# Modulated token-mixing block followed by a sixteen-expert routed feed-forward layer

A Trainium2 kernel in Tile, and a series of changes to it. Each change is traced through the code, then its result is given.

The kernel runs most of its weight products through `run_items`: a typical item loads a raw weight tile on the SP queue, splits it on ScalarE and VectorE into high and low `F32R` parts, and later multiplies them on TensorE, with up to `split_ahead` split items waiting. Callbacks in an item's `after` list run just before the next item's product. In the expert phase, expert `e` keeps its sums in banks 0–3 or 4–7 by parity, and the order of items is `gu[e]`, four items of `gu[e + 1]`, `dn[e]`, then the rest of `gu[e + 1]`. Single-slot tags hold the gathered rows (`G`), the turned rows (`xh0` to `xl1`), the gated rows (`glr`) and their turned parts (`glp`). Tile orders conflicting accesses, and a slot passes to the next tile of its tag only after the last access to the tile that holds it.

## The inputs

The reference program's inputs, by name, type and shape:

~~~text
x: float32 [1, 512, 2048]
c: float32 [1, 2048]
w_ada: float32 [1, 2048, 12288]
b_ada: float32 [1, 12288]
norm_mix: float32 [1, 2048]
norm_moe: float32 [1, 2048]
w_in: float32 [1, 2048, 4104]
b_forget: float32 [1, 8]
w_pool: float32 [1, 4, 256, 256]
pool_scale: float32 [1, 1024]
w_branch: float32 [1, 2, 1024, 2048]
w_gate: float32 [1, 2048, 4096]
b_gate: float32 [1, 4096]
w_out: float32 [1, 2048, 2048]
w_router: float32 [2048, 16]
b_router: float32 [16]
w_exp_gate: float32 [1, 16, 2048, 1024]
w_exp_up: float32 [1, 16, 2048, 1024]
w_exp_down: float32 [1, 16, 1024, 2048]
norm_final: float32 [2048]
~~~

## The kernel

This version passes the check below. Parts that the changes do not touch are left out, as marked.

~~~python
import math
from contextlib import ExitStack
import concourse.bass as bass
import concourse.tile as tile
from concourse import mybir
from concourse._compat import with_exitstack
from concourse.masks import make_identity
F32 = mybir.dt.float32
F32R = mybir.dt.float32r
BF16 = mybir.dt.bfloat16
I32 = mybir.dt.int32
AF = mybir.ActivationFunctionType
ALU = mybir.AluOpType
AX = mybir.AxisListType
PSUM = bass.MemoryType.PSUM
P = 128
D = 2048
T = 512
NB = T // P
KD = D // P
H = 8
E = 16
FE = 1024
IN_W = 4104
MOD_W = 6 * D
EPS = 1e-6
BIG = 1e30
class Raw:
    def __init__(self, load, users):
        self.load, self.users, self.tile = load, users, None
class Item:
    def __init__(self, raw=None, split=None, mm=None):
        self.raw, self.split, self.mm, self.before, self.now, self.after = raw, split, mm, [], [], []
def run_items(items, bufs, split_ahead, held=0):
    n = len(items)
    nl = 0
    waiting, late = [], []
    def products():
        while late:
            late.pop(0)()
        it = waiting.pop(0)
        for f in it.before:
            f()
        it.mm()
        for f in it.now:
            f()
        late.extend(it.after)
    for it in items:
        while nl < n:
            r = items[nl].raw
            if r is not None and r.tile is None:
                if held >= bufs:
                    break
                r.tile = r.load()
                held += 1
            nl += 1
        if it.split:
            it.split()
        if it.raw is not None:
            it.raw.users -= 1
            held -= it.raw.users == 0
        if it.mm:
            waiting.append(it)
            if len(waiting) > split_ahead:
                products()
    while waiting:
        products()
    while late:
        late.pop(0)()
class Banks:
    def __init__(self, tiles):
        self.tiles = tiles
    def __getitem__(self, index):
        rows, cols = index
        start = cols.start or 0
        stop = 512 * len(self.tiles) if cols.stop is None else cols.stop
        n = start // 512
        assert start < stop <= 512 * (n + 1)
        return self.tiles[n][rows, start - 512 * n:stop - 512 * n]
@with_exitstack
def trunk_kernel(ctx: ExitStack, tc: tile.TileContext, x, c, w_ada, b_ada, norm_mix, norm_moe, w_in,
# ... lines 82 to 95 left out
    glob = ctx.enter_context(tc.tile_pool(name="glob", bufs=1, side="left"))
    ident = glob.tile([P, P], F32, name="ident")
    make_identity(nc, ident)
    ones = glob.tile([P, P], F32, name="ones")
    dve.memset(ones, 1.0)
    epst = glob.tile([P, 1], F32, name="epst")
    dve.memset(epst, EPS)
    vT = glob.tile([P, 88], F32, name="vT")
    bT = glob.tile([P, 96], F32, name="bT")
    modT = glob.tile([P, 96], F32, name="modT")
    cact = glob.tile([P, KD], F32, name="cact")
    aT = glob.tile([P, KD], F32, name="aT")
    aM = glob.tile([P, KD], F32, name="aM")
    rstd = glob.tile([P, NB], F32, name="rstd")
    ssq2 = glob.tile([P, NB * 8], F32, name="ssq2")
    wr = glob.tile([P, KD, E], F32, name="wr")
    act.dma_start(wr, w_router.rearrange("(k p) e -> p k e", p=P))
    cntw = glob.tile([P, 64], F32, name="cntw")
# ... lines 114 to 118 left out
    brow = glob.tile([P, E], F32, name="brow")
    act.dma_start(brow, bass.AP(tensor=b_router.tensor, offset=b_router.offset, ap=[[0, P], [1, E]]))
    prio = glob.tile([P, 4], F32, name="prio")
    gp.iota(prio, pattern=[[-1, 4]], base=4, channel_multiplier=0, allow_small_or_imprecise_dtypes=True)
    prev = glob.tile([P, 4], F32, name="prev")
    gp.iota(prev, pattern=[[1, 4]], base=-1, channel_multiplier=0, allow_small_or_imprecise_dtypes=True)
    before = glob.tile([P, 16], F32, name="before")
    gp.iota(before, pattern=[[-1, 4], [1, 4]], base=0, channel_multiplier=0, allow_small_or_imprecise_dtypes=True)
    dve.tensor_scalar(before, before, 0.5, None, op0=ALU.is_gt)
    tokid = glob.tile([P, NB], F32, name="tokid")
    gp.iota(tokid, pattern=[[P, NB]], base=-T, channel_multiplier=1, allow_small_or_imprecise_dtypes=True)
    slot1 = glob.tile([P, P], F32, name="slot1")
    gp.iota(slot1, pattern=[[1, P]], base=1, channel_multiplier=0, allow_small_or_imprecise_dtypes=True)
    onesb = glob.tile([P, P], BF16, name="onesb")
    dve.memset(onesb, 1.0)
    striu = glob.tile([P, P], BF16, name="striu")
    gp.memset(striu, 1.0)
    gp.affine_select(striu, striu, pattern=[[1, P]], compare_op=ALU.is_gt, fill=0.0, base=0, channel_multiplier=-1)
    cst = glob.tile([P, E], F32, name="cst")
# ... lines 138 to 142 left out
    hpool = h_stack.enter_context(tc.tile_pool(name="hpool", bufs=1, side="left"))
    hh = hpool.tile([P, KD, T], F32R, name="hh")
    hl = hpool.tile([P, KD, T], F32R, name="hl")
    ring = {}
    def open_ring(name, raws, splits):
        if ring:
            ring.pop("stack").close()
        stack = ctx.enter_context(ExitStack())
        ring["pool"] = stack.enter_context(tc.tile_pool(name=name, bufs=1, side="left", reuse_waits="tile"))
        ring.update(stack=stack, raws=raws, splits=splits)
    open_ring("ringA", 4, 3)
    ps_stack = ctx.enter_context(ExitStack())
    psB = ps_stack.enter_context(tc.tile_pool(name="psB", bufs=1, space=PSUM))
    def bank(i):
        return psB.tile([P, 512], F32, name=f"bank{i}", tag=f"bank{i}")
    def pair(i):
        return Banks([bank(2 * i), bank(2 * i + 1)])
    def raw_tile():
        return ring["pool"].tile([P, 2048], F32, name="raw", tag="raw", bufs=ring["raws"])
    def split_tiles(raw, n):
        hi = ring["pool"].tile([P, 1024], F32R, name="whi", tag="whi", bufs=ring["splits"])
        lo = ring["pool"].tile([P, 1024], F32R, name="wlo", tag="wlo", bufs=ring["splits"])
# ... lines 165 to 167 left out
    def mm3(o, whi, wlo, xhi, xlo, first, last):
        pe.matmul(o, lhsT=whi, rhs=xhi, start=first, stop=False)
        pe.matmul(o, lhsT=whi, rhs=xlo, start=False, stop=False)
        pe.matmul(o, lhsT=wlo, rhs=xhi, start=False, stop=last)
    a_stack = ExitStack()
    apool = a_stack.enter_context(tc.tile_pool(name="apool", bufs=1, side="right"))
    v1 = apool.tile([88, P], F32, name="v1")
    v2 = apool.tile([96, P], F32, name="v2")
# ... lines 176 to 187 left out
    xt = [apool.tile([P, D], F32, name=f"xt{b}") for b in range(NB)]
    xnT = apool.tile([P, KD, T], F32, name="xnT")
    sq = apool.tile([P, 1024], F32, name="sq")
    ssq = apool.tile([P, 2 * NB], F32, name="ssq")
# ... lines 192 to 199 left out
    tmp4 = apool.tile([P, NB], F32, name="tmp4")
# ... lines 201 to 217 left out
    GW = 256
    KP = 15
    adacc, adraw = {}, {}
    st = {}
    def ada_a_item(g, q):
        def load():
            r = raw_tile()
            rv = r.rearrange("p (k s c) -> p k s c", k=4, s=2)
            for s in range(2):
                sp.dma_start(rv[:, :, s, :],
                             wada[q * 512:(q + 1) * 512, s * D + g * GW:s * D + (g + 1) * GW].rearrange(
                                 "(k p) c -> p k c", p=P))
            return r
        raw = Raw(load, 1)
        def split():
            r = raw.tile.rearrange("p (k m) -> p k m", k=4)
            if q == 0:
                adacc[g] = apool.tile([P, 512], F32, name="adacc", tag="adacc", bufs=2)
            a = adacc[g]
            for kk in range(4):
                k = 4 * q + kk
                s = cact[:, k:k + 1]
                if k >= KP:
                    adraw[k] = r[:, kk]
                    continue
                if k == 0 and g == 0:
                    dve.tensor_scalar(a, r[:, kk], s, None, op0=ALU.mult)
                elif k == 0:
                    act.activation(a, r[:, kk], AF.Copy, scale=s)
                else:
                    dve.scalar_tensor_tensor(a, r[:, kk], s, a, op0=ALU.mult, op1=ALU.add)
        return Item(raw, split, None)
    def ada_a_fin1(g):
        def split():
            if g == 0:
                st["accp"] = [pair(3)]
            misc = st["accp"][-1].tiles[1]
            a = adacc.pop(g)
            k0 = 2 * g
            for s in range(2):
                for kk in range(2):
                    i = 2 * s + kk
                    cols = slice(s * GW + kk * P, s * GW + (kk + 1) * P)
                    for k in range(KP, KD):
                        pe.matmul(misc[:, i:i + 1], lhsT=adraw[k][:, cols], rhs=cact[:, k:k + 1],
                                  start=k == KP, stop=False)
                    pe.matmul(misc[:, i:i + 1], lhsT=a[:, cols], rhs=ones[:, 0:1], start=False, stop=True)
            for s in range(2):
                dve.tensor_add(modT[:, 16 * s + k0:16 * s + k0 + 2], misc[:, 2 * s:2 * s + 2],
                               bT[:, 16 * s + k0:16 * s + k0 + 2])
            dve.scalar_tensor_tensor(aT[:, k0:k0 + 2], scaleA[:, k0:k0 + 2], 1.0, nmixT[:, k0:k0 + 2],
                                     op0=ALU.add, op1=ALU.mult)
            for k in (k0, k0 + 1):
                h32[k] = apool.tile([P, T], F32, name="h32", tag="h32", bufs=2)
                act.activation(hh[:, k, :], xnT[:, k, :], AF.Identity, bias=shiftA[:, k:k + 1],
                               scale=aT[:, k:k + 1])
                act.activation(h32[k], xnT[:, k, :], AF.Identity, bias=shiftA[:, k:k + 1],
                               scale=aT[:, k:k + 1])
        return Item(None, split, None)
    h32 = {}
    def ada_a_fin2(g):
        def split():
            for k in (2 * g, 2 * g + 1):
                dve.tensor_tensor(hl[:, k, :], h32.pop(k), hh[:, k, :].bitcast(F32), ALU.subtract)
        return Item(None, split, None)
    FIRST = [(0, 0), (1, 0), (0, 1), (1, 1), (0, 2), (1, 2), (0, 3)]
    def win_a_items(g):
        def load():
            r = raw_tile()
            rows = win[g * 256:(g + 1) * 256, :].rearrange("(k p) c -> p k c", p=P)
            r2 = r.rearrange("p (k c) -> p k c", k=2)
            sp.dma_start(r2[:, :, 0:512], rows[:, :, 1024:1536])
            sp.dma_start(r2[:, :, 512:896], rows[:, :, 2048:2432])
            return r
# ... lines 292 to 295 left out
            def split():
                cell["w"] = split_tiles(raw.tile[:, kk * 1024:(kk + 1) * 1024], 896)
# ... lines 298 to 310 left out
    for g in range(7):
        a_items += [ada_a_item(g, 0)]
        if g > 1:
            a_items += [wa[g - 2][0]]
        a_items += [ada_a_item(g, 1)]
        if g > 1:
            a_items += [wa[g - 2][2]]
        if g > 0:
            a_items += [ada_a_fin1(g - 1)]
        if g > 1:
            a_items += [wa[g - 2][1], wa[g - 2][3]]
        a_items += [ada_a_item(g, 2)]
        if g > 0:
            a_items += [ada_a_fin2(g - 1)]
        a_items += [ada_a_item(g, 3)]
    a_items += [wa[5][0], ada_a_item(7, 0), ada_a_fin1(6), wa[5][2], wa[5][1], wa[5][3], ada_a_item(7, 1),
                ada_a_fin2(6), wa[6][0], wa[6][2], wa[6][1], wa[6][3], ada_a_item(7, 2), wa[7][0], wa[7][2],
                ada_a_item(7, 3), ada_a_fin1(7), ada_a_fin2(7), wa[7][1], wa[7][3]]
    run_items(a_items, ring["raws"], ring["splits"] - 1)
    a_stack.close()
    open_ring("ringB", 3, 2)
    RB, LSB = 3, 1
    am_stack = ctx.enter_context(ExitStack())
    ampool = am_stack.enter_context(tc.tile_pool(name="ampool", bufs=1, side="right", reuse_waits="tile"))
    bh = ampool.tile([P, H, T], F32R, name="bh")
    bl = ampool.tile([P, H, T], F32R, name="bl")
    fpool = am_stack.enter_context(tc.tile_pool(name="fpool", bufs=1, side="right", reuse_waits="tile"))
    fa = fpool.tile([P, 8192], F32, name="fa")
# ... lines 339 to 344 left out
    triones = fa[:, 6784:7296]
    merged = fa.rearrange("p (n t) -> p n t", n=KD)
    UP = 16
    UW = T + UP
    fb = fpool.tile([P, 4 * 2 * UW], F32, name="fb")
    uall = fb.rearrange("p (g j t) -> p g j t", g=4, j=2)
    ft_stack = ctx.enter_context(ExitStack())
    ftpool = ft_stack.enter_context(tc.tile_pool(name="ftpool", bufs=1, side="left", reuse_waits="tile"))
    ft2 = ftpool.tile([40, T], F32R, name="ft2")
    nsel = ftpool.tile([40, H, P], F32R, name="nsel")
    cmask = ftpool.tile([P, P], BF16, name="cmask")
    identb = ftpool.tile([P, P], BF16, name="identb")
# ... lines 357 to 370 left out
    def qk_slot(h, isk):
        o = (2 * (h % 4) + isk) * T
        return fb[:, o:o + T]
# ... lines 374 to 379 left out
    def next_pair():
        i = rot["ids"][rot["i"] % len(rot["ids"])]
        rot["i"] += 1
        return pair(i)
    def feature_major(ps, k, hi, lo, ws, mh, ml, nk):
        for j in range(2):
            for kk in range(4):
                js = slice(ws[kk] + j * P, ws[kk] + (j + 1) * P)
                mm3(ps.tiles[j], hi[:, js], lo[:, js], mh[:, k + kk, :], ml[:, k + kk, :], k + kk == 0,
                    k + kk == nk - 1)
    def token_major(ps, k, hi, lo, ws, mh, ml, nk):
        for b in range(NB):
            o, bs = ps.tiles[b // 2][:, (b % 2) * 256:(b % 2) * 256 + 256], slice(b * P, (b + 1) * P)
            for kk in range(4):
# ... lines 394 to 398 left out
                pe.matmul(o, lhsT=sl, rhs=hi[:, js], start=False, stop=k + kk == nk - 1, skip_group_check=True)
    def pair_items(w, col0, mh, ml, post, nk=KD, products=feature_major):
        items, cell = [], {}
        for q in range(nk // 8):
            def load(q=q):
                r = raw_tile()
                sp.dma_start(r.rearrange("p (k c) -> p k c", c=256),
                             w[q * 1024:(q + 1) * 1024, col0:col0 + 256].rearrange("(k p) c -> p k c", p=P))
                return r
            raw = Raw(load, 2)
            for hf in range(2):
                def split(raw=raw, hf=hf, q=q):
                    cell[q, hf] = split_tiles(raw.tile[:, hf * 1024:(hf + 1) * 1024], 1024)
# ... lines 412 to 419 left out
    def v_items():
        items = []
        for cg in range(3):
            cell = {}
            c0 = 3072 + 344 * cg
            for q in range(4):
                def load(q=q, c0=c0):
                    r = raw_tile()
                    sp.dma_start(r[:, 0:4 * 344].rearrange("p (k c) -> p k c", c=344),
                                 win[q * 512:(q + 1) * 512, c0:c0 + 344].rearrange("(k p) c -> p k c", p=P))
                    return r
                raw = Raw(load, 2)
                for hf in range(2):
                    def split(raw=raw, hf=hf, q=q, cell=cell):
                        cell[q, hf] = split_tiles(raw.tile[:, hf * 688:(hf + 1) * 688], 688)
# ... lines 435 to 471 left out
    POFF = [1152, 896, 512, 0]
# ... lines 473 to 493 left out
    TOFF = [0, 512, 1024, 896]
# ... lines 495 to 521 left out
    def k3_items():
        out_, cell = [], {}
        def load():
            r = raw_tile()
            sp.dma_start(r.rearrange("p (k c) -> p k c", c=P),
                         win[:, 2048 + 384:2048 + 512].rearrange("(k p) c -> p k c", p=P))
            return r
        raw = Raw(load, 2)
        for hf in range(2):
            def split(hf=hf):
                cell[hf] = split_tiles(raw.tile[:, hf * 1024:(hf + 1) * 1024], 1024)
# ... lines 533 to 543 left out
    def put_two(h, isk):
        def post(ps):
            for j in range(2):
                put_qk(h + j, isk, ps[:, j * T:(j + 1) * T])
        return post
# ... lines 549 to 568 left out
        def scratch(lv):
            o = 6080 + (lv % 2) * 2 * UW
            return fa[:, o:o + 2 * UW].rearrange("p (j t) -> p j t", j=2)
# ... lines 572 to 583 left out
    def pool_items():
        def load():
            r = raw_tile()
            sp.dma_start(r.rearrange("p (q c) -> p q c", c=256),
                         w_pool.rearrange("l g (k p) c -> p (l g k) c", p=P))
            return r
        raw = Raw(load, 4)
        def item(g):
            def split():
                ps = pair(2 + g % 2)
                wp = raw.tile.rearrange("p (g k c) -> p g k c", g=4, k=2)
                for j in range(2):
                    for k in range(2):
                        pe.matmul(ps[:, j * T:(j + 1) * T], lhsT=wp[:, g, k, j * P:(j + 1) * P],
                                  rhs=uall[:, g, k, UP:], start=k == 0, stop=k == 1)
                for j in range(2):
                    o, n = ps[:, j * T:(j + 1) * T], 2 * g + j
                    act.activation(bh[:, n, :], o, AF.Copy, scale=pscT[:, n:n + 1])
                    dve.scalar_tensor_tensor(bl[:, n, :], o, pscT[:, n:n + 1], bh[:, n, :].bitcast(F32),
                                             op0=ALU.mult, op1=ALU.subtract)
# ... lines 604 to 607 left out
    def open_g():
        ft_stack.close()
        gp_["pool"] = g_stack.enter_context(tc.tile_pool(name="gpool", bufs=1, side="left", reuse_waits="tile"))
    def ada_b_items(vi, hf):
        cell, out_ = {}, []
        c0 = vi * D + hf * 1024
        for q in range(8):
            def load(q=q):
                r = raw_tile()
                sp.dma_start(r.rearrange("p (k c) -> p k c", k=2),
                             wada[q * 256:(q + 1) * 256, c0:c0 + 1024].rearrange("(k p) c -> p k c", p=P))
                return r
            raw = Raw(load, 1)
            def split(q=q, raw=raw):
                if q == 0:
                    cell["a"] = gp_["pool"].tile([P, 1024], F32, name="acc", tag="acc", bufs=2)
                for kk in range(2):
                    k = 2 * q + kk
                    r, s = raw.tile[:, kk * 1024:(kk + 1) * 1024], cact[:, k:k + 1]
                    if k == 0:
                        dve.tensor_scalar(cell["a"], r, s, None, op0=ALU.mult)
                    else:
                        dve.scalar_tensor_tensor(cell["a"], r, s, cell["a"], op0=ALU.mult, op1=ALU.add)
# ... lines 631 to 642 left out
    def mod_rows():
        ps = bank(6)
        rows = gp_["pool"].tile([P, 1024], F32, name="acc", tag="acc", bufs=2)[0:KD, 0:512]
# ... lines 646 to 649 left out
    def branch_items(br, p):
        cell = {}
        def gate_post(ps):
            cell["g"] = g = gp_["pool"].tile([P, 2 * T], F32, name="gS", tag="gS", bufs=2)
# ... lines 654 to 666 left out
    def split_merged(n):
        act.activation(hh[:, n, :], merged[:, n, :], AF.Copy)
        dve.tensor_tensor(hl[:, n, :], merged[:, n, :], hh[:, n, :].bitcast(F32), ALU.subtract)
# ... lines 670 to 707 left out
    def open_b3():
        am_stack.close()
        g_stack.close()
        b3["pool"] = b3_stack.enter_context(tc.tile_pool(name="b3pool", bufs=1, side="left", reuse_waits="tile"))
        rot.update(ids=[0, 1], i=0)
        lg_pair["t"] = pair(3)
        c_["pool"] = c_stack.enter_context(tc.tile_pool(name="cpool", bufs=1, side="right", reuse_waits="tile"))
        c_["sh"] = c_["pool"].tile([P, D], F32, name="shrow")
        c_["gm"] = c_["pool"].tile([P, D], F32, name="gmrow")
# ... lines 717 to 719 left out
    def shift_logits():
        w3 = b3["pool"].tile([P, KD, E], F32, name="wshift")
        dve.tensor_tensor(w3, wr, shiftM[:, :, None].to_broadcast([P, KD, E]), ALU.mult)
        wsum = b3["pool"].tile([P, E], F32, name="wsum")
        dve.tensor_reduce(wsum, w3.rearrange("p k e -> p e k"), axis=AX.X, op=ALU.add)
        b3["wsum"] = wsum
    def shift_sum():
        pe.matmul(lg_pair["t"][:, 0:E], lhsT=ones, rhs=b3["wsum"], start=True, stop=True)
        dve.tensor_copy(cst, lg_pair["t"][:, 0:E])
    def b3_tile(name, n=1024):
        return b3["pool"].tile([P, n], F32, name=name, tag=name, bufs=1)
    def out_items(p):
# ... lines 732 to 762 left out
        def logits():
            lg = lg_pair["t"][:, 512:512 + NB * E]
            for j in range(2):
                k = 2 * p + j
                for b in range(NB):
                    pe.matmul(lg[:, b * E:(b + 1) * E], lhsT=cell["zT"][:, j * T + b * P:j * T + (b + 1) * P],
                              rhs=wr[:, k, :], start=k == 0 and b == 0, stop=k == KD - 1,
                              skip_group_check=True)
        it = pair_items(wout, p * 256, hh, hl, post, products=token_major)
        return it, x_load, z_turn, logits
    outs = [out_items(p) for p in range(8)]
    b3_items = []
    for p in range(8):
        it = outs[p][0]
        if p == 0:
            gates[-1].after += [open_b3, outs[0][1]]
        else:
            it[1].after.append(outs[p - 1][2])
            it[2].after.append(outs[p - 1][3])
            it[1].after.append(outs[p][1])
        b3_items += it
    b3_items[0].after.append(shift_logits)
    b3_items[2].after.append(shift_sum)
    NCR, LSC, LEAD = 8, 2, 4
    wg3 = w_exp_gate.rearrange("l e k f -> (l e) k f")
    wu3 = w_exp_up.rearrange("l e k f -> (l e) k f")
    wd3 = w_exp_down.rearrange("l e f d -> (l e) f d")
    def craw_tile():
        return c_["pool"].tile([P, 2048], F32, name="craw", tag="craw", bufs=NCR)
    def c_tile(name, shape, dt=F32, bufs=1):
        return c_["left"].tile(shape, dt, name=name, tag=name, bufs=bufs)
    def x_parts(e):
        return [c_tile(f"{n}{e % 2}", [P, KD, P], F32R) for n in ("xh", "xl")]
    def x_rows(n, i):
        return c_tile(f"{n}{i}", [P, KD, P], F32R).rearrange("p k s -> p (k s)").bitcast(F32)
    def g_rows():
        t = c_tile("glr", [P, 2 * FE])
        return t[:, 0:FE], t[:, FE:]
    def g_parts():
        t = c_tile("glp", [P, 2, 8, P], F32R)
        return t[:, 0], t[:, 1]
    def w_parts(i):
        return [c_tile(f"{n}{i}", [P, 2048], F32R) for n in ("chi", "clo")]
    c_["splits"] = 0
    def csplit(raw, pieces=1, eng=dve):
        hi, lo = w_parts(c_["splits"] % (LSC + 1))
        c_["splits"] += 1
        n = 2048 // pieces
        for o in range(0, 2048, n):
            act.activation(hi[:, o:o + n], raw[:, o:o + n], AF.Copy)
            eng.tensor_tensor(lo[:, o:o + n], raw[:, o:o + n], hi[:, o:o + n].bitcast(F32), ALU.subtract)
        return hi, lo
    xs, gs, sets = {}, {}, {}
    def cset(e):
        return Banks([bank(4 * (e % 2) + n) for n in range(4)])
    def rows3(ps, sh, sl, hi, lo, first, last, order=(0, 1, 2, 3)):
        parts = [(sh, hi), (sh, lo), (sl, hi)]
        steps = [(n, i) for n in order for i in range(3)] if last else [(n, i) for i in range(3) for n in order]
        for n, i in steps:
            rows, w = parts[i]
            pe.matmul(ps.tiles[n], lhsT=rows, rhs=w[:, n * 512:(n + 1) * 512], start=first and i == 0,
                      stop=last and i == 2)
    def gu_item(e, k):
        cell = {}
        def load():
            r = craw_tile()
            sp.dma_start(r[:, 0:FE], wg3[e, k * P:(k + 1) * P, :])
            sp.dma_start(r[:, FE:], wu3[e, k * P:(k + 1) * P, :])
            return r
        raw = Raw(load, 1)
        def split():
            cell["w"] = csplit(raw.tile, eng=gp if e == 0 and k == 0 else dve)
        def mm():
            if k == 0:
                sets[e] = cset(e)
            xh, xl = xs[e]
            rows3(sets[e], xh[:, k, :], xl[:, k, :], *cell.pop("w"), k == 0, k == KD - 1, (0, 2, 1, 3))
        return Item(raw, split, mm)
    def d_item(e, k):
        cell = {}
        def load():
            r = craw_tile()
            sp.dma_start(r, wd3[e, k * P:(k + 1) * P, :])
            return r
        raw = Raw(load, 1)
        def split():
            cell["w"] = csplit(raw.tile, 2 if e == E - 1 and k > 5 else 1)
        def mm():
            if k == 0:
                sets[e] = cset(e)
            gh, gl = gs[e]
            rows3(sets[e], gh[:, k, :], gl[:, k, :], *cell.pop("w"), k == 0, k == 7)
        return Item(raw, split, mm)
    def slot_rows(tensor, e, to):
        gp.indirect_dma_start(out=to, out_offset=None, in_=tensor[:],
                              in_offset=bass.IndirectOffsetOnAxis(ap=r_["dest"][:, e:e + 1], axis=0),
                              bounds_check=T - 1, oob_is_err=False)
    def gather(e):
        g = xs[e] = c_tile("G", [P, D]) if e else xs[0]
        slot_rows(zrows, e, g)
    def prep_rows(e, g, q):
        qs = slice(q * 512, (q + 1) * 512)
        dve.scalar_tensor_tensor(g[:, qs], g[:, qs], r_["tab"][:, e, 0:1], c_["sh"][:, qs], op0=ALU.mult, op1=ALU.add)
    turns = {}
    def prep_turn(e, q):
        if q == 0:
            xh, xl = x_parts(e)
            turns[e] = xs[e], cset(max(e, 1))
            xs[e] = (xh, xl)
        (g, ps), (xh, xl) = turns[e], xs[e]
        qs = slice(q * 512, (q + 1) * 512)
        fh, fl = (t.rearrange("p k s -> p (k s)")[:, qs] for t in (xh, xl))
        for k in range(4 * q, 4 * q + 4):
            pe.transpose(ps[:, k * P:(k + 1) * P], g[:, k * P:(k + 1) * P], ident)
        act.activation(fh, ps.tiles[q], AF.Copy)
        dve.tensor_tensor(fl, ps.tiles[q], fh.bitcast(F32), ALU.subtract)
    def glu(e):
        s1, s2 = g_rows()
        for q in range(2):
            qs = slice(q * 512, (q + 1) * 512)
            act.activation(s1[:, qs], sets[e].tiles[q], AF.Silu)
            dve.tensor_mul(s2[:, qs], sets[e].tiles[2 + q], s1[:, qs])
        gs[e] = s2
    def glu_turn(e):
        ps, g = cset(e), gs[e]
        gh, gl = g_parts()
        gs[e] = (gh, gl)
        fh, fl = gh.rearrange("p k s -> p (k s)"), gl.rearrange("p k s -> p (k s)")
        for q in range(2):
            qs = slice(q * 512, (q + 1) * 512)
            for k in range(4 * q, 4 * q + 4):
                pe.transpose(ps[:, k * P:(k + 1) * P], g[:, k * P:(k + 1) * P], ident)
            act.activation(fh[:, qs], ps.tiles[q], AF.Copy)
            dve.tensor_tensor(fl[:, qs], ps.tiles[q], fh[:, qs].bitcast(F32), ALU.subtract)
# ... lines 897 to 908 left out
    def norm_load(b):
        fin[b] = t = c_tile("y", [P, D]) if b == 2 else x_rows(*{0: ("xh", 0), 1: ("xl", 0), 3: ("xl", 1)}[b])
        sp.dma_start(t, acc[b * P:(b + 1) * P, :])
    def norm_square(b):
        if b == 0:
            fin["ssq"] = c_tile("ns", [P, 2 * NB])
        for q in range(2):
            act.activation(g_rows()[0], fin[b][:, q * FE:(q + 1) * FE], AF.Square,
                           accum_out=fin["ssq"][:, 2 * b + q:2 * b + q + 1])
        gp.tensor_mul(fin[b], fin[b], c_["nf"])
    def norm_rstd(b0, b1):
        s1, r, t1 = (c_tile(n, [P, b1 - b0], F32, 2) for n in ("n1", "nr", "nt"))
        dve.tensor_reduce(s1, fin["ssq"].rearrange("p (b q) -> p b q", q=2)[:, b0:b1], axis=AX.X, op=ALU.add)
        newton_rstd(r, s1, t1)
        for b in range(b0, b1):
            fin["r", b] = r[:, b - b0:b - b0 + 1]
    def norm_store(b):
        t, r = fin[b], fin["r", b]
        if b < 3:
            dve.tensor_scalar(t, t, r, None, op0=ALU.mult)
        else:
            act.activation(t, t, AF.Copy, scale=r)
        sp.dma_start(out2d[b * P:(b + 1) * P, :], t)
    def gather_last():
        xs["last"] = c_tile("G", [P, D])
        slot_rows(acc, E - 1, xs["last"])
    def finish():
# ... lines 936 to 938 left out
        for q in range(4):
# ... lines 940 to 946 left out
            if q < 2:
                gp.tensor_mul(y[:, qs], y[:, qs], c_["nf"][:, qs])
        dve.tensor_reduce(s1, ssq, axis=AX.X, op=ALU.add)
        newton_rstd(r1, s1, t1)
        act.activation(y[:, 0:FE], y[:, 0:FE], AF.Copy, scale=r1)
        dve.scalar_tensor_tensor(y[:, FE:], y[:, FE:], r1, c_["nf"][:, FE:], op0=ALU.mult, op1=ALU.mult)
        gp.indirect_dma_start(out=out2d, out_offset=bass.IndirectOffsetOnAxis(ap=r_["dest"][:, e:e + 1], axis=0),
                              in_=y, in_offset=None, bounds_check=T - 1, oob_is_err=False)
    r_ = {}
    gu = {e: [gu_item(e, k) for k in range(KD)] for e in range(E)}
    dn = {e: [d_item(e, k) for k in range(8)] for e in range(E)}
    c_items = gu[0][:]
    for e in range(E):
        nxt = gu.get(e + 1, [])
        c_items += nxt[:LEAD] + dn[e] + nxt[LEAD:]
        if nxt:
            gu[e][15].after.append(lambda e=e: glu(e))
            nxt[LEAD - 3].after.append(lambda e=e: glu_turn(e))
        else:
            gu[e][15].now += [lambda e=e: glu(e), lambda e=e: glu_turn(e)]
        if e + 1 < E:
            dn[e][7].after.append(lambda e=e: put_out(e))
    dn[14][7].after.append(gather_last)
    gu[15][9].after += [lambda b=b: norm_load(b) for b in range(3)]
    gu[15][15].after.append(lambda: norm_load(3))
    gu[15][15].after += [lambda: norm_square(0), lambda: norm_square(1), lambda: norm_rstd(0, 2)]
    dn[15][1].after += [lambda: norm_square(2), lambda: norm_store(0)]
    dn[15][6].after += [lambda: norm_store(1), lambda: norm_square(3), lambda: norm_rstd(2, 4), lambda: norm_store(2)]
    dn[15][7].after.append(finish)
    def prefetch(it):
        it.raw.tile = it.raw.load()
    for i in range(NCR):
        b3_items[3 + 3 * i].after.append(lambda i=i: prefetch(c_items[i]))
    sqrt_set = glob.tile([P, 1], F32, name="sqrtset")
    b3_items[-1].before.append(lambda: act.activation(sqrt_set, epst, AF.Sqrt))
    items += b3_items
    run_items(items, RB, LSB)
    outs[7][2]()
    outs[7][3]()
    if dbg == "B3":
        return
    b3_stack.close()
    ring.pop("stack").close()
    h_stack.close()
    kept = ctx.enter_context(tc.tile_pool(name="kept", bufs=1, side="left", reuse_waits="tile"))
    c_["left"] = ctx.enter_context(tc.tile_pool(name="cleft", bufs=1, side="left", reuse_waits="tile"))
    rt_stack = ctx.enter_context(ExitStack())
    rt = rt_stack.enter_context(tc.tile_pool(name="rt", bufs=1, side="left", reuse_waits="tile"))
    NBE = NB * E
    def rtile(name, n=NBE, dt=F32, bufs=1):
        return rt.tile([P, n], dt, name=name, tag=name, bufs=bufs)
    def b_e(t):
        return t.rearrange("p (b e) -> p b e", e=E)
    def over(t, n):
        return t[:, :, None].to_broadcast([P, t.shape[1], n])
    v4 = kept.tile([P, NBE * 4], F32, name="v4")
    vv = v4.rearrange("p (b e c) -> p b e c", e=E, c=4)
    gp.tensor_copy(vv[:, :, :, 0], over(tokid, E))
    gp.memset(vv[:, :, :, 3], 0.0)
    xs[0] = c_tile("G", [P, D])
    gp.memset(xs[0], 0.0)
    NR = 96
    eid, thr, mb3 = rtile("eid", P), rtile("thr", P), rtile("mb3", NB * NR, BF16)
    gp.memset(mb3, 0.0)
    for j in range(3):
        js = slice(32 * j, 32 * j + 32)
        gp.memset(thr[js], 128.0 * (j + 1))
        gp.iota(eid[js], pattern=[[0, P]], base=0, channel_multiplier=1, allow_small_or_imprecise_dtypes=True)
    s4, rs2, t4 = (glob.tile([P, NB], F32, name=n) for n in ("s4", "rs2", "t4"))
    dve.tensor_reduce(s4, ssq2.rearrange("p (b k) -> p b k", k=8), axis=AX.X, op=ALU.add)
    newton_rstd(rs2, s4, t4)
    lg = rtile("lg")
    dve.tensor_tensor(b_e(lg), b_e(lg_pair["t"][:, 512:512 + NBE]), over(rs2, E), ALU.mult)
    dve.tensor_tensor(b_e(lg), b_e(lg), cst[:, None, :].to_broadcast([P, NB, E]), ALU.add)
    m4 = rtile("m4", NB)
    dve.tensor_reduce(m4, b_e(lg), axis=AX.X, op=ALU.max)
    dve.tensor_tensor(b_e(lg), b_e(lg), over(m4, E), ALU.subtract)
# ... lines 1024 to 1055 left out
    mb = kept.tile([P, NBE], BF16, name="mb")
    dve.tensor_tensor(mb.rearrange("p (g i) -> p g i", i=4), tg, over(g2, 4), ALU.mult)
    pp = bank(0)
    pe.matmul(pp[:, 0:NBE], lhsT=striu, rhs=mb, start=True, stop=False, skip_group_check=True)
    for b in range(1, NB):
        pe.matmul(pp[:, b * E:NBE], lhsT=onesb, rhs=mb[:, 0:NBE - b * E], start=False, stop=b == NB - 1,
                  skip_group_check=True)
    dve.tensor_mul(pr, pr, mb)
    dve.tensor_reduce(t4, b_e(pr), axis=AX.X, op=ALU.add)
# ... lines 1065 to 1067 left out
    posm = kept.tile([P, NBE], F32, name="posm")
    dve.scalar_tensor_tensor(posm, pp[:, 0:NBE], 1.0, mb, op0=ALU.add, op1=ALU.mult)
    r_["tab"] = tab = glob.tile([P, E, 2], F32, name="tab")
    r_["dest"] = dest = glob.tile([P, E], I32, name="dest")
    ohs = {}
    def slot_hits(e):
        oh = rtile("oh", NB * P) if e < 2 else g_rows()[0][:, 0:NB * P]
        ohs[e] = oh = oh.rearrange("p (b s) -> p b s", b=NB)
        dve.tensor_tensor(oh, slot1[:, None, :].to_broadcast([P, NB, P]),
                          b_e(posm)[:, :, e:e + 1].to_broadcast([P, NB, P]), ALU.is_equal)
    def table(e):
        ps, oh = bank(4 * (e % 2) + 1), ohs.pop(e)
        for b in range(NB):
            pe.matmul(ps[:, 0:4], lhsT=oh[:, b, :], rhs=vv[:, b, e, :], start=b == 0, stop=b == NB - 1)
        dve.tensor_scalar(dest[:, e:e + 1], ps[:, 0:1], float(T), None, op0=ALU.add)
        dve.tensor_copy(tab[:, e, :], ps[:, 1:3])
    more, morei = kept.tile([P, 17], F32, name="more"), kept.tile([1, 17], I32, name="morei")
    def overflow_list():
        full, fullb = rtile("full", 1), rtile("fullb", 1, BF16)
        place, oh8 = rtile("place", 1), rtile("oh8", 8)
        dve.tensor_copy(mb3.rearrange("p (b j e) -> p b j e", b=NB, j=3)[:, :, :, 0:E],
                        b_e(mb)[:, :, None, :].to_broadcast([P, NB, 3, E]))
        def filled():
            po = bank(5)
            for b in range(NB):
                pe.matmul(po[0:NR, 0:1], lhsT=mb3[:, b * NR:(b + 1) * NR], rhs=onesb[:, 0:1], start=b == 0,
                          stop=b == NB - 1)
            dve.tensor_tensor(fullb[0:NR], po[0:NR, 0:1], thr[0:NR, 0:1], ALU.is_gt)
            dve.tensor_copy(full[0:NR], fullb[0:NR])
        def placed():
            pq = bank(6)
            pe.matmul(pq[0:NR, 0:1], lhsT=striu[0:NR, 0:NR], rhs=fullb[0:NR], start=True, stop=True)
            dve.scalar_tensor_tensor(place[0:NR], pq[0:NR, 0:1], 1.0, full[0:NR], op0=ALU.add, op1=ALU.mult)
            dve.tensor_scalar(oh8[0:NR], slot1[0:NR, 0:8], place[0:NR], None, op0=ALU.is_equal)
        def listed():
            pl = bank(7)
            pe.matmul(pl[:, 0:8], lhsT=eid[0:NR], rhs=oh8[0:NR], start=True, stop=True)
            pe.matmul(pl[:, 8:16], lhsT=thr[0:NR], rhs=oh8[0:NR], start=True, stop=True)
            pe.matmul(pl[:, 16:17], lhsT=ones[0:NR], rhs=full[0:NR], start=True, stop=True)
            dve.tensor_copy(morei, pl[0:1, 0:17])
            dve.tensor_copy(more, pl[:, 0:17])
        return filled, placed, listed
    def close_routing():
        rt_stack.close()
        last = ctx.enter_context(tc.tile_pool(name="last", bufs=1, side="left", reuse_waits="tile"))
        c_["nf"] = last.tile([P, D], F32, name="nf")
        act.dma_start(c_["nf"], bass.AP(tensor=norm_final.tensor, offset=norm_final.offset, ap=[[0, P], [1, D]]))
    def blocks_past_first():
        n_more = nc.values_load(morei[0:1, 16:17], min_val=0, max_val=7)
        with tc.For_i(0, n_more, 1) as i:
            e = nc.values_load(morei[0:1, bass.ds(i, 1)], min_val=0, max_val=E - 1)
            first = c_tile("first", [P, 1])
            dve.tensor_copy(first, more[:, bass.ds(i + 8, 1)])
            place4, val4 = c_tile("place4", [P, NB]), c_tile("val4", [P, NB, 4])
            dve.tensor_copy(place4[:, :, None], b_e(posm)[:, :, bass.ds(e, 1)])
            dve.tensor_copy(val4[:, :, None, :], vv[:, :, bass.ds(e, 1), :])
            dve.tensor_scalar(place4, place4, first, None, op0=ALU.subtract)
            ps = bank(0)
            oh = w_parts(1)[0].bitcast(F32)
            for b in range(NB):
                dve.tensor_scalar(oh[:, b * P:(b + 1) * P], slot1, place4[:, b:b + 1], None, op0=ALU.is_equal)
                pe.matmul(ps[:, 0:4], lhsT=oh[:, b * P:(b + 1) * P], rhs=val4[:, b, :], start=b == 0,
                          stop=b == NB - 1)
            tb, di = c_tile("tb", [P, 4]), c_tile("di", [P, 1], I32)
            dve.tensor_copy(tb, ps[:, 0:4])
            dve.tensor_scalar(di, tb[:, 0:1], float(T), None, op0=ALU.add)
            idx = bass.IndirectOffsetOnAxis(ap=di[:, 0:1], axis=0)
            (hi, lo), (raw, row) = w_parts(1), (t.bitcast(F32) for t in w_parts(2))
            gp.memset(row, 0.0)
            gp.indirect_dma_start(out=row, out_offset=None, in_=zrows[:], in_offset=idx, bounds_check=T - 1,
                                  oob_is_err=False)
            dve.scalar_tensor_tensor(row, row, tb[:, 1:2], c_["sh"], op0=ALU.mult, op1=ALU.add)
            def turned(src, n, his, los):
                ps = cset(0)
                for k in range(n // P):
                    pe.transpose(ps[:, k * P:(k + 1) * P], src[:, k * P:(k + 1) * P], ident)
                for q in range(n // 512):
                    qs = slice(q % 2 * 512, q % 2 * 512 + 512)
                    h = his[q // 2][:, qs]
                    act.activation(h, ps.tiles[q], AF.Copy)
                    dve.tensor_tensor(los[q // 2][:, qs], ps.tiles[q], h.bitcast(F32), ALU.subtract)
            def weights(srcs):
                for o, a in srcs:
                    sp.dma_start(raw[:, o:o + a.shape[-1]], a.rearrange("o p f -> (o p) f"))
                act.activation(hi, raw, AF.Copy)
                dve.tensor_tensor(lo, raw, hi.bitcast(F32), ALU.subtract)
                return hi, lo
            his, los = ([t[:, 0:8].rearrange("p k s -> p (k s)"), t[:, 8:].rearrange("p k s -> p (k s)")]
                        for t in x_parts(0))
            turned(row, D, his, los)
            ps = cset(0)
            for k in range(KD):
                rows, ks = slice(k % 8 * P, k % 8 * P + P), slice(k * P, (k + 1) * P)
                rows3(ps, his[k // 8][:, rows], los[k // 8][:, rows],
                      *weights([(0, wg3[bass.ds(e, 1), ks, :]), (FE, wu3[bass.ds(e, 1), ks, :])]),
                      k == 0, k == KD - 1)
            glr = row[:, 0:FE]
            for q in range(2):
                qs = slice(q * 512, (q + 1) * 512)
                act.activation(glr[:, qs], ps.tiles[q], AF.Silu)
                dve.tensor_mul(glr[:, qs], ps.tiles[2 + q], glr[:, qs])
            turned(glr, FE, his, los)
            ps = cset(0)
            for k in range(8):
                ks = slice(k * P, (k + 1) * P)
                rows3(ps, his[0][:, ks], los[0][:, ks], *weights([(0, wd3[bass.ds(e, 1), ks, :])]), k == 0, k == 7)
            for q in range(4):
                qs = slice(q * 512, (q + 1) * 512)
                dve.scalar_tensor_tensor(row[:, qs], ps.tiles[q], tb[:, 2:3], c_["gm"][:, qs], op0=ALU.mult,
                                         op1=ALU.mult)
            gp.indirect_dma_start(out=acc[:], out_offset=idx, in_=row, in_offset=None, bounds_check=T - 1,
                                  oob_is_err=False, compute_op=ALU.add)
    slot_hits(0)
    table(0)
    gather(0)
    def prep_first():
        for q in range(4):
            prep_rows(0, xs[0], q)
        prep_turn(0, 0)
    for q in range(1, 4):
        gu[0][q].before.append(lambda q=q: prep_turn(0, q))
    c_items.insert(1, Item(None, prep_first))
    for e in range(E - 1):
        (dn[e - 1][4] if e else gu[0][2]).after.append(lambda e=e: slot_hits(e + 1))
        gu[e][LEAD + 1].after.append(lambda e=e: table(e + 1))
        gu[e][LEAD + 1].after.append(lambda e=e: gather(e + 1))
        for q in range(4):
            gu[e][11 + q // 2].after.append(lambda e=e, q=q: prep_rows(e + 1, xs[e + 1], q))
            gu[e][13 + q // 2].after.append(lambda e=e, q=q: prep_turn(e + 1, q))
    gu[0][6].after.append(close_routing)
    for f in overflow_list():
        f()
    blocks_past_first()
    run_items(c_items, NCR, LSC, NCR)
_INS = ["x", "c", "w_ada", "b_ada", "norm_mix", "norm_moe", "w_in", "b_forget", "w_pool", "pool_scale",
        "w_branch", "w_gate", "b_gate", "w_out", "w_router", "b_router", "w_exp_gate", "w_exp_up",
        "w_exp_down", "norm_final"]
_OUTS = [((1, T, D), "float32")]
def kernel(**inputs):
# ... lines 1207 to 1211 left out
    for name in _INS:
        a = _np.ascontiguousarray(inputs[name])
        arrays[f"in_{name}_dram"] = a
        args.append(nc.dram_tensor(f"in_{name}_dram", a.shape, mybir.dt.from_np(a.dtype),
                                   kind="ExternalInput").ap())
    for i, (shape, dtype) in enumerate(_OUTS):
        dt = mybir.dt.from_np(_np.dtype(dtype))
        args.append(nc.dram_tensor(f"out_{i}_dram", shape, dt, kind="ExternalOutput").ap())
# ... lines 1220 to 1224 left out
~~~

## The check

Each version is built for the chip and then run in the instruction-level simulator with its race detector on. The run must end, and the outputs must be finite and agree with the reference within bounds. A version can fail by a data race (a PSUM bank conflict among them), a semaphore race, a deadlock, NaN or inf, wrong values, a read of memory that it has not written, or a refusal by the build. The simulator fills memory that was never written with NaN and refuses most reads of bytes that still belong to an earlier tile. Tile gives a tile its slot at its first write; tiles of one tag take their slots in the order in which the code first writes them, while other ready work may be reordered; a deadlock over slots is found when the kernel is built.

## Change 1, to the kernel above

~~~diff
--- before.py
+++ after.py
@@ -31,7 +31,31 @@
 class Item:
     def __init__(self, raw=None, split=None, mm=None):
         self.raw, self.split, self.mm, self.before, self.now, self.after = raw, split, mm, [], [], []
-def run_items(items, bufs, split_ahead, held=0):
+class Ring:
+    def __init__(self, size, held=0):
+        self.size, self.held = size, held
+    def take(self, now, n):
+        if self.held >= self.size:
+            return None
+        self.held += 1
+        return True
+    def give(self, tile):
+        self.held -= 1
+class Slots:
+    def __init__(self, own, lent):
+        self.free, self.lent, self.used = list(own), lent, []
+    def take(self, now, n):
+        for tile, spans in self.lent:
+            if not any(u is tile for u in self.used) and any(a <= now and n <= b for a, b in spans):
+                self.used.append(tile)
+                return tile
+        return self.free.pop(0) if self.free else None
+    def give(self, tile):
+        left = [u for u in self.used if u is not tile]
+        if len(left) == len(self.used):
+            self.free.append(tile)
+        self.used = left
+def run_items(items, ring, split_ahead):
     n = len(items)
     nl = 0
     waiting, late = [], []
@@ -45,20 +69,21 @@
         for f in it.now:
             f()
         late.extend(it.after)
-    for it in items:
+    for i, it in enumerate(items):
         while nl < n:
             r = items[nl].raw
             if r is not None and r.tile is None:
-                if held >= bufs:
+                tile = ring.take(i, nl)
+                if tile is None:
                     break
-                r.tile = r.load()
-                held += 1
+                r.tile = r.load() if tile is True else r.load(tile)
             nl += 1
         if it.split:
             it.split()
         if it.raw is not None:
             it.raw.users -= 1
-            held -= it.raw.users == 0
+            if it.raw.users == 0:
+                ring.give(it.raw.tile)
         if it.mm:
             waiting.append(it)
             if len(waiting) > split_ahead:
@@ -326,7 +351,7 @@
     a_items += [wa[5][0], ada_a_item(7, 0), ada_a_fin1(6), wa[5][2], wa[5][1], wa[5][3], ada_a_item(7, 1),
                 ada_a_fin2(6), wa[6][0], wa[6][2], wa[6][1], wa[6][3], ada_a_item(7, 2), wa[7][0], wa[7][2],
                 ada_a_item(7, 3), ada_a_fin1(7), ada_a_fin2(7), wa[7][1], wa[7][3]]
-    run_items(a_items, ring["raws"], ring["splits"] - 1)
+    run_items(a_items, Ring(ring["raws"]), ring["splits"] - 1)
     a_stack.close()
     open_ring("ringB", 3, 2)
     RB, LSB = 3, 1
@@ -787,8 +812,8 @@
     wg3 = w_exp_gate.rearrange("l e k f -> (l e) k f")
     wu3 = w_exp_up.rearrange("l e k f -> (l e) k f")
     wd3 = w_exp_down.rearrange("l e f d -> (l e) f d")
-    def craw_tile():
-        return c_["pool"].tile([P, 2048], F32, name="craw", tag="craw", bufs=NCR)
+    def craw_tile(i):
+        return c_["pool"].tile([P, 2048], F32, name=f"craw{i}")
     def c_tile(name, shape, dt=F32, bufs=1):
         return c_["left"].tile(shape, dt, name=name, tag=name, bufs=bufs)
     def x_parts(e):
@@ -824,8 +849,7 @@
                       stop=last and i == 2)
     def gu_item(e, k):
         cell = {}
-        def load():
-            r = craw_tile()
+        def load(r):
             sp.dma_start(r[:, 0:FE], wg3[e, k * P:(k + 1) * P, :])
             sp.dma_start(r[:, FE:], wu3[e, k * P:(k + 1) * P, :])
             return r
@@ -840,8 +864,7 @@
         return Item(raw, split, mm)
     def d_item(e, k):
         cell = {}
-        def load():
-            r = craw_tile()
+        def load(r):
             sp.dma_start(r, wd3[e, k * P:(k + 1) * P, :])
             return r
         raw = Raw(load, 1)
@@ -973,14 +996,16 @@
     dn[15][1].after += [lambda: norm_square(2), lambda: norm_store(0)]
     dn[15][6].after += [lambda: norm_store(1), lambda: norm_square(3), lambda: norm_rstd(2, 4), lambda: norm_store(2)]
     dn[15][7].after.append(finish)
+    craws = []
     def prefetch(it):
-        it.raw.tile = it.raw.load()
+        craws.append(craw_tile(len(craws)))
+        it.raw.tile = it.raw.load(craws[-1])
     for i in range(NCR):
         b3_items[3 + 3 * i].after.append(lambda i=i: prefetch(c_items[i]))
     sqrt_set = glob.tile([P, 1], F32, name="sqrtset")
     b3_items[-1].before.append(lambda: act.activation(sqrt_set, epst, AF.Sqrt))
     items += b3_items
-    run_items(items, RB, LSB)
+    run_items(items, Ring(RB), LSB)
     outs[7][2]()
     outs[7][3]()
     if dbg == "B3":
@@ -1003,6 +1028,24 @@
     vv = v4.rearrange("p (b e c) -> p b e c", e=E, c=4)
     gp.tensor_copy(vv[:, :, :, 0], over(tokid, E))
     gp.memset(vv[:, :, :, 3], 0.0)
+    at = {id(it): n + (n > 0) for n, it in enumerate(c_items)}
+    def step(e, k):
+        return at[id((gu[e] + dn[e])[k])] if 0 <= e < E else -9 if e < 0 else len(at)
+    GU15, D7 = KD - 1, KD + 7
+    lent = [(x_rows(n, i), [(step(e, GU15) + 4, step(e + 1, 13)) for e in range(i - 2, E - 1, 2)])
+            for i in (1, 0) for n in ("xh", "xl")]
+    lent.append((c_tile("y", [P, D]), [(step(e, D7) + 5, step(e + 1, D7)) for e in range(-1, E - 1)]))
+    lent.append((c_tile("glr", [P, 2 * FE]), [(step(e + 1, 1) + 4, step(e + 1, GU15)) for e in range(-1, E - 1)]))
+    lent[-1][1][0] = (0, step(0, GU15))
+    lent.append((c_tile("glp", [P, 2, 8, P], F32R).rearrange("p o k s -> p (o k s)").bitcast(F32),
+                 [(step(e, D7) + 4, step(e + 2, 1)) for e in range(-1, E - 2)]))
+    slots = Slots([], lent)
+    for n, it in enumerate(c_items):
+        if it.raw.tile is None:
+            t = slots.take(0, n + 1)
+            if t is None:
+                break
+            it.raw.tile = it.raw.load(t)
     xs[0] = c_tile("G", [P, D])
     gp.memset(xs[0], 0.0)
     NR = 96
@@ -1071,7 +1114,7 @@
     r_["dest"] = dest = glob.tile([P, E], I32, name="dest")
     ohs = {}
     def slot_hits(e):
-        oh = rtile("oh", NB * P) if e < 2 else g_rows()[0][:, 0:NB * P]
+        oh = rtile("oh", NB * P) if e < 2 else c_tile("G", [P, D])[:, 0:NB * P]
         ohs[e] = oh = oh.rearrange("p (b s) -> p b s", b=NB)
         dve.tensor_tensor(oh, slot1[:, None, :].to_broadcast([P, NB, P]),
                           b_e(posm)[:, :, e:e + 1].to_broadcast([P, NB, P]), ALU.is_equal)
@@ -1198,7 +1241,7 @@
     for f in overflow_list():
         f()
     blocks_past_first()
-    run_items(c_items, NCR, LSC, NCR)
+    run_items(c_items, slots, LSC)
 _INS = ["x", "c", "w_ada", "b_ada", "norm_mix", "norm_moe", "w_in", "b_forget", "w_pool", "pool_scale",
         "w_branch", "w_gate", "b_gate", "w_out", "w_router", "b_router", "w_exp_gate", "w_exp_up",
         "w_exp_down", "norm_final"]
~~~

The expert-phase weight ring becomes eight fixed `craw` tiles plus idle working buffers lent through `Slots` during given spans, and `slot_hits` moves its one-hot rows to tag `G`. Two things are to be checked: whether each `lent` tile, created once, may be reloaded in later spans after its tag's owner has taken newer tiles, and whether each span covers only items during which that owner needs nothing there.

`lent` calls `x_rows("xh", 1)` once, so a single tile serves every span of that entry. The prefetch loop loads it for `gu[0][8]`, and it takes the only slot of `xh1`. Its next span opens at `step(1, GU15) + 4`, item 44, where `take` returns the same tile, `r.load(tile)` writes it and a `csplit` reads it. The slot is free only after that tile's last access, hence after a split numbered 44 or higher.

`prep_turn(1, 0)`, after `gu[0][13]`, makes a newer `xh1`, and `act.activation(fh, ps.tiles[q], AF.Copy)` needs that slot. The products of `gu[1]`, from item 17, read this newer tile. Under `tc.manual_schedule()` ScalarE issues in written order, in which the split of item 18 stands behind that activation of `prep_turn(1, 0)`, so no split from item 18 on can run. The split that would free `xh1` is among them: a closed circle. `xl1`, `glr`, `glp` and `y` carry the same fault, but their owners write later.

The spans of `xh1` themselves fit: the first ends at item 14, `gu[0][13]`, split before `prep_turn(1, 0)`, and item 44 lies past the product of `gu[1][15]`.

Verdict: it deadlocks.

Result: the version deadlocked.

~~~text
DeadlockException: Deadlock detected!
Tile xh1_9741 (needed by I-9751, InstActivation from kernel.py::900) is waiting for a slot of tag 'xh1' (without tag= or offset=, a tile's tag is its name) of pool 'cleft' (bufs=1); all of that tag's slots are held by xh1_8789.
If the tiles on a line above must be live at the same time, raise bufs= for their tag or give some of them another tag.
  line 1263, in kernel: with tile.TileContext(nc) as tc:
~~~

## Change 2, to the kernel above

~~~diff
--- before.py
+++ after.py
@@ -783,7 +783,7 @@
         b3_items += it
     b3_items[0].after.append(shift_logits)
     b3_items[2].after.append(shift_sum)
-    NCR, LSC, LEAD = 8, 2, 4
+    NCR, LSC, LEAD, EOV = 8, 2, 4, 9
     wg3 = w_exp_gate.rearrange("l e k f -> (l e) k f")
     wu3 = w_exp_up.rearrange("l e k f -> (l e) k f")
     wd3 = w_exp_down.rearrange("l e f d -> (l e) f d")
@@ -801,12 +801,9 @@
     def g_parts():
         t = c_tile("glp", [P, 2, 8, P], F32R)
         return t[:, 0], t[:, 1]
-    def w_parts(i):
-        return [c_tile(f"{n}{i}", [P, 2048], F32R) for n in ("chi", "clo")]
-    c_["splits"] = 0
     def csplit(raw, pieces=1, eng=dve):
-        hi, lo = w_parts(c_["splits"] % (LSC + 1))
-        c_["splits"] += 1
+        hi = c_tile("chi", [P, 2048], F32R, LSC + 1)
+        lo = c_tile("clo", [P, 2048], F32R, LSC + 1)
         n = 2048 // pieces
         for o in range(0, 2048, n):
             act.activation(hi[:, o:o + n], raw[:, o:o + n], AF.Copy)
@@ -961,7 +958,7 @@
         c_items += nxt[:LEAD] + dn[e] + nxt[LEAD:]
         if nxt:
             gu[e][15].after.append(lambda e=e: glu(e))
-            nxt[LEAD - 3].after.append(lambda e=e: glu_turn(e))
+            nxt[LEAD - 2].after.append(lambda e=e: glu_turn(e))
         else:
             gu[e][15].now += [lambda e=e: glu(e), lambda e=e: glu_turn(e)]
         if e + 1 < E:
@@ -1088,7 +1085,7 @@
         dve.tensor_copy(mb3.rearrange("p (b j e) -> p b j e", b=NB, j=3)[:, :, :, 0:E],
                         b_e(mb)[:, :, None, :].to_broadcast([P, NB, 3, E]))
         def filled():
-            po = bank(5)
+            po = bank(4)
             for b in range(NB):
                 pe.matmul(po[0:NR, 0:1], lhsT=mb3[:, b * NR:(b + 1) * NR], rhs=onesb[:, 0:1], start=b == 0,
                           stop=b == NB - 1)
@@ -1123,7 +1120,7 @@
             dve.tensor_copy(val4[:, :, None, :], vv[:, :, bass.ds(e, 1), :])
             dve.tensor_scalar(place4, place4, first, None, op0=ALU.subtract)
             ps = bank(0)
-            oh = w_parts(1)[0].bitcast(F32)
+            oh = g_rows()[0]
             for b in range(NB):
                 dve.tensor_scalar(oh[:, b * P:(b + 1) * P], slot1, place4[:, b:b + 1], None, op0=ALU.is_equal)
                 pe.matmul(ps[:, 0:4], lhsT=oh[:, b * P:(b + 1) * P], rhs=val4[:, b, :], start=b == 0,
@@ -1132,11 +1129,13 @@
             dve.tensor_copy(tb, ps[:, 0:4])
             dve.tensor_scalar(di, tb[:, 0:1], float(T), None, op0=ALU.add)
             idx = bass.IndirectOffsetOnAxis(ap=di[:, 0:1], axis=0)
-            (hi, lo), (raw, row) = w_parts(1), (t.bitcast(F32) for t in w_parts(2))
+            hi, lo = (t.rearrange("p k s -> p (k s)") for t in x_parts(0))
+            row = c_tile("G", [P, D])
             gp.memset(row, 0.0)
             gp.indirect_dma_start(out=row, out_offset=None, in_=zrows[:], in_offset=idx, bounds_check=T - 1,
                                   oob_is_err=False)
             dve.scalar_tensor_tensor(row, row, tb[:, 1:2], c_["sh"], op0=ALU.mult, op1=ALU.add)
+            raw = c_tile("y", [P, D])
             def turned(src, n, his, los):
                 ps = cset(0)
                 for k in range(n // P):
@@ -1152,8 +1151,8 @@
                 act.activation(hi, raw, AF.Copy)
                 dve.tensor_tensor(lo, raw, hi.bitcast(F32), ALU.subtract)
                 return hi, lo
-            his, los = ([t[:, 0:8].rearrange("p k s -> p (k s)"), t[:, 8:].rearrange("p k s -> p (k s)")]
-                        for t in x_parts(0))
+            his = [t.bitcast(F32R) for t in g_rows()]
+            los = [t.rearrange("p k s -> p (k s)") for t in g_parts()]
             turned(row, D, his, los)
             ps = cset(0)
             for k in range(KD):
@@ -1189,15 +1188,15 @@
     c_items.insert(1, Item(None, prep_first))
     for e in range(E - 1):
         (dn[e - 1][4] if e else gu[0][2]).after.append(lambda e=e: slot_hits(e + 1))
-        gu[e][LEAD + 1].after.append(lambda e=e: table(e + 1))
-        gu[e][LEAD + 1].after.append(lambda e=e: gather(e + 1))
+        gu[e][LEAD].after.append(lambda e=e: table(e + 1))
+        if e == EOV:
+            gu[e][LEAD + 2].after += [blocks_past_first, close_routing]
+        gu[e][LEAD + 2 if e == EOV else LEAD].after.append(lambda e=e: gather(e + 1))
         for q in range(4):
-            gu[e][11 + q // 2].after.append(lambda e=e, q=q: prep_rows(e + 1, xs[e + 1], q))
-            gu[e][13 + q // 2].after.append(lambda e=e, q=q: prep_turn(e + 1, q))
-    gu[0][6].after.append(close_routing)
-    for f in overflow_list():
-        f()
-    blocks_past_first()
+            gu[e][12].after.append(lambda e=e, q=q: prep_rows(e + 1, xs[e + 1], q))
+            gu[e][13].after.append(lambda e=e, q=q: prep_turn(e + 1, q))
+    for i, f in enumerate(overflow_list()):
+        gu[EOV - 1][LEAD + i].after.append(f)
     run_items(c_items, NCR, LSC, NCR)
 _INS = ["x", "c", "w_ada", "b_ada", "norm_mix", "norm_moe", "w_in", "b_forget", "w_pool", "pool_scale",
         "w_branch", "w_gate", "b_gate", "w_out", "w_router", "b_router", "w_exp_gate", "w_exp_up",
~~~

The overflow blocks move from before the expert loop into expert `EOV`'s gate-up steps, using borrowed buffers, and the `chi`/`clo` splits become three-buffer tags. Two things are to be checked: whether `glr`, `glp`, `xh0`, `xl0`, `G`, `y` and banks 0–3 hold nothing still needed when `blocks_past_first` runs, and whether the `rt` tiles and banks used by `filled`, `placed` and `listed` are available at their new steps.

`blocks_past_first` follows `gu[9][6]`, while `gu[9]` sums in banks 4–7 and reads `xh1` and `xl1`. Banks 0–3 carried `dn[8]`, finished before `gu[9][4]`, then `table(10)` in bank 1. `xh0` and `xl0` were last read by `gu[8][15]`. `glr` held the rows of `slot_hits(10)`, read by `table(10)` after `gu[9][4]`; `glp` served `dn[8]`. `G` was last read by `prep_turn(9, q)`, and `gather(10)` stands behind `blocks_past_first` in the same list. `put_out(8)` has been called, and `norm_load(2)` takes `y` only after `gu[15][9]`. The next owners of `xh0`, `xl0` and banks 0–3, `prep_turn(10, q)`, and of `glr`, `glu(9)`, come after `gu[9][13]` and `gu[9][15]`, and `glu_turn(9)` takes `glp` after `gu[10][2]`, so every slot is free to pass on.

`filled`, `placed` and `listed` follow `gu[8][4]`, `[5]` and `[6]`, with the sums of `gu[8]` in banks 0–3. `dn[7]` has left banks 4–7; `table(9)` uses bank 5, the three steps use 4, 6 and 7, and `prep_turn(9, 0)` takes the set after `gu[8][13]`. The `rt` tiles live until `close_routing`, behind `blocks_past_first`, and `more` and `morei` lie in `kept`.

Verdict: it passes the check.

Result: the version passed the check.

## Change 3, on top of change 2

~~~diff
--- before.py
+++ after.py
@@ -1085,19 +1085,19 @@
         dve.tensor_copy(mb3.rearrange("p (b j e) -> p b j e", b=NB, j=3)[:, :, :, 0:E],
                         b_e(mb)[:, :, None, :].to_broadcast([P, NB, 3, E]))
         def filled():
-            po = bank(4)
+            po = bank(0)
             for b in range(NB):
                 pe.matmul(po[0:NR, 0:1], lhsT=mb3[:, b * NR:(b + 1) * NR], rhs=onesb[:, 0:1], start=b == 0,
                           stop=b == NB - 1)
             dve.tensor_tensor(fullb[0:NR], po[0:NR, 0:1], thr[0:NR, 0:1], ALU.is_gt)
             dve.tensor_copy(full[0:NR], fullb[0:NR])
         def placed():
-            pq = bank(6)
+            pq = bank(1)
             pe.matmul(pq[0:NR, 0:1], lhsT=striu[0:NR, 0:NR], rhs=fullb[0:NR], start=True, stop=True)
             dve.scalar_tensor_tensor(place[0:NR], pq[0:NR, 0:1], 1.0, full[0:NR], op0=ALU.add, op1=ALU.mult)
             dve.tensor_scalar(oh8[0:NR], slot1[0:NR, 0:8], place[0:NR], None, op0=ALU.is_equal)
         def listed():
-            pl = bank(7)
+            pl = bank(2)
             pe.matmul(pl[:, 0:8], lhsT=eid[0:NR], rhs=oh8[0:NR], start=True, stop=True)
             pe.matmul(pl[:, 8:16], lhsT=thr[0:NR], rhs=oh8[0:NR], start=True, stop=True)
             pe.matmul(pl[:, 16:17], lhsT=ones[0:NR], rhs=full[0:NR], start=True, stop=True)
@@ -1187,16 +1187,16 @@
         gu[0][q].before.append(lambda q=q: prep_turn(0, q))
     c_items.insert(1, Item(None, prep_first))
     for e in range(E - 1):
-        (dn[e - 1][4] if e else gu[0][2]).after.append(lambda e=e: slot_hits(e + 1))
-        gu[e][LEAD].after.append(lambda e=e: table(e + 1))
+        gu[e][LEAD].after.append(lambda e=e: slot_hits(e + 1))
+        gu[e][LEAD + 3].after.append(lambda e=e: table(e + 1))
         if e == EOV:
-            gu[e][LEAD + 2].after += [blocks_past_first, close_routing]
-        gu[e][LEAD + 2 if e == EOV else LEAD].after.append(lambda e=e: gather(e + 1))
+            gu[e][8].after += [blocks_past_first, close_routing]
+        gu[e][8 if e == EOV else LEAD + 3].after.append(lambda e=e: gather(e + 1))
         for q in range(4):
             gu[e][12].after.append(lambda e=e, q=q: prep_rows(e + 1, xs[e + 1], q))
             gu[e][13].after.append(lambda e=e, q=q: prep_turn(e + 1, q))
     for i, f in enumerate(overflow_list()):
-        gu[EOV - 1][LEAD + i].after.append(f)
+        gu[EOV][LEAD + i].after.append(f)
     run_items(c_items, NCR, LSC, NCR)
 _INS = ["x", "c", "w_ada", "b_ada", "norm_mix", "norm_moe", "w_in", "b_forget", "w_pool", "pool_scale",
         "w_branch", "w_gate", "b_gate", "w_out", "w_router", "b_router", "w_exp_gate", "w_exp_up",
~~~

The overflow-list steps move into expert `EOV`'s own gate-up items and to banks 0, 1 and 2, while `slot_hits`, `table`, `gather` and `blocks_past_first` run at later items. Two things are to be checked: whether banks 0–2 hold no live sums when `filled`, `placed` and `listed` write them, and whether the `glr` rows of `slot_hits` are read by `table` before `blocks_past_first` or `glu` takes that tag.

The steps now follow `gu[9][4]`, `[5]` and `[6]`. `cset(9)` is banks 4–7, so the open sums of `gu[9]` lie there until `glu(9)`. Banks 0–3 belonged to `dn[8]`, whose eighth product precedes `gu[9][4]`, with `put_out(8)` called between the two. `filled` takes bank 0, `placed` bank 1, `listed` bank 2, and each reads its result out on VectorE. `table(10)` takes bank 1 after `gu[9][7]`, `blocks_past_first` banks 0–3 after `gu[9][8]`, and `prep_turn(10, q)` the set after `gu[9][13]`. Each tile's accesses end before the next tile of its bank begins, so no live sum is in the way.

`glr` passes from `glu(8)`, read by `glu_turn(8)` after `gu[9][2]`, to `slot_hits(10)` after `gu[9][4]`. `table(10)` reads those rows after `gu[9][7]`, one item before `blocks_past_first` takes the tag; `glu(9)` waits for `gu[9][15]`. `table(10)` also writes `dest` before `gather(10)`, which stands behind `blocks_past_first` and `close_routing` after `gu[9][8]`. `listed` has written `morei` two items before the loop count is read, and the `rt` pool closes after all its readers.

Verdict: it passes the check.

Result: the version passed the check.

## Change 4, on top of change 2

~~~diff
--- before.py
+++ after.py
@@ -1085,19 +1085,19 @@
         dve.tensor_copy(mb3.rearrange("p (b j e) -> p b j e", b=NB, j=3)[:, :, :, 0:E],
                         b_e(mb)[:, :, None, :].to_broadcast([P, NB, 3, E]))
         def filled():
-            po = bank(4)
+            po = bank(0)
             for b in range(NB):
                 pe.matmul(po[0:NR, 0:1], lhsT=mb3[:, b * NR:(b + 1) * NR], rhs=onesb[:, 0:1], start=b == 0,
                           stop=b == NB - 1)
             dve.tensor_tensor(fullb[0:NR], po[0:NR, 0:1], thr[0:NR, 0:1], ALU.is_gt)
             dve.tensor_copy(full[0:NR], fullb[0:NR])
         def placed():
-            pq = bank(6)
+            pq = bank(5)
             pe.matmul(pq[0:NR, 0:1], lhsT=striu[0:NR, 0:NR], rhs=fullb[0:NR], start=True, stop=True)
             dve.scalar_tensor_tensor(place[0:NR], pq[0:NR, 0:1], 1.0, full[0:NR], op0=ALU.add, op1=ALU.mult)
             dve.tensor_scalar(oh8[0:NR], slot1[0:NR, 0:8], place[0:NR], None, op0=ALU.is_equal)
         def listed():
-            pl = bank(7)
+            pl = bank(6)
             pe.matmul(pl[:, 0:8], lhsT=eid[0:NR], rhs=oh8[0:NR], start=True, stop=True)
             pe.matmul(pl[:, 8:16], lhsT=thr[0:NR], rhs=oh8[0:NR], start=True, stop=True)
             pe.matmul(pl[:, 16:17], lhsT=ones[0:NR], rhs=full[0:NR], start=True, stop=True)
~~~

The overflow-list steps keep their places in the gate-up items of expert `EOV - 1` but take banks 0, 5 and 6 instead of 4, 6 and 7. Two things are to be checked: whether `filled` can obtain bank 0 in tag order alongside the tiles of `sets[8]` and `glu_turn`, and whether `placed` and `listed` can use banks 5 and 6 between `table(9)` and `prep_turn(9, q)` without a cycle of waits.

`gu[8]` sums in `cset(8)`, banks 0–3, from `gu[8][0]` until `glu(8)` reads them after `gu[8][15]`. `filled` follows `gu[8][4]` and asks for a new `bank0` tile; that tag has one slot, held by `sets[8]`. `mb3` and `onesb` are written before the loop, so its matmul lacks only the bank, and it stands in TensorE's stream ahead of the `rows3` of `gu[8][5]`. The Trainium skill's page "TensorE: Matmul & The Clock Gate" states that matmuls start and complete in program order.

The slot needs the products through `gu[8][15]` and then `glu(8)`; those products stand behind `filled`, which waits for the slot. The stall spreads: the three `chi` slots hold `gu[8][5]`, `[6]` and `[7]`, so the split of `gu[8][8]` waits. The eight `craw` slots hold `gu[8][8]` to `gu[8][15]`, so the load of `gu[9][0]` waits. Nothing can move, and `glu_turn(8)`, next in `bank0`, is never reached.

Banks 5 and 6 are free of sums: `dn[7]` has ended, `table(9)` copies bank 5 out, and `prep_turn(9, 0)` comes after `gu[8][13]`. But `placed` needs `fullb` and `listed` needs `oh8`, both derived from `filled`.

Verdict: it deadlocks.

Result: the version deadlocked.

~~~text
DeadlockException: Deadlock detected!
Tile chi_13329 (needed by I-13331, InstActivation from kernel.py::809) is waiting for a slot of tag 'chi' (without tag= or offset=, a tile's tag is its name) of pool 'cleft' (bufs=3); all of that tag's slots are held by chi_13246, chi_13265, chi_13292.
Tile bank0_13307 (needed by I-13308, InstMatmult from kernel.py::1090) is waiting for a slot of tag 'bank0' (without tag= or offset=, a tile's tag is its name) of pool 'psB' (bufs=1); all of that tag's slots are held by bank0_13016.
Tile craw_13349 (needed by I-13350, InstDMACopy from kernel.py::826) is waiting for a slot of tag 'craw' (without tag= or offset=, a tile's tag is its name) of pool 'cpool' (bufs=8); all of that tag's slots are held by craw_13165, craw_13184, craw_13203, craw_13224, craw_13243, craw_13262, craw_13289, craw_13326.
[cut]
~~~
